# A change to a kernel

A Trainium2 kernel in Tile. Each change is traced through the code before it is run; then its result is given, and at the end why.

## The inputs

From the reference program:

~~~python
D_MODEL = 2048
BATCH = 1
SEQ = 256
DEPTH = 1
PLE_DIM = 256
D_FF = 5632
DIFF_HEADS = 8
DIFF_HEAD_DIM = 64
DIFF_V_DIM = 2 * DIFF_HEAD_DIM
DIFF_WIDTH = DIFF_HEADS * 2 * DIFF_HEAD_DIM
HGRN_HEADS = 8
HGRN_K = 128
HGRN_V = 128
HGRN_WIDTH = HGRN_HEADS * HGRN_K
HGRN_CHUNK = 64
Q_BLOCK = 128
REL_BUCKETS = 32
REL_MAX_DIST = 128
N_IN = 3 * DIFF_WIDTH + 4 * HGRN_WIDTH + 2 * D_MODEL
EPS = 1e-6
kernel_name = "hybrid_diffattn_hgrn2_macaron_block"
_drawn_inputs = setup_inputs
def setup_inputs(seed: int = 0) -> dict:
    key = jax.random.key(seed)
    ks = jax.random.split(key, 32)
    def nrm(k, shape, scale):
        return jax.random.normal(k, shape, jnp.float32) * scale
    def gain(k, shape):
        return 1.0 + 0.1 * jax.random.normal(k, shape, jnp.float32)
    L = DEPTH
    return {
        'x': nrm(ks[0], (BATCH, SEQ, D_MODEL), 1.0),
        'p': nrm(ks[1], (L, BATCH, SEQ, PLE_DIM), 1.0),
        'ffn1_norm': gain(ks[2], (L, D_MODEL)),
        'ffn1_w_gate': nrm(ks[3], (L, D_MODEL, D_FF), D_MODEL ** -0.5),
        'ffn1_w_up': nrm(ks[4], (L, D_MODEL, D_FF), D_MODEL ** -0.5),
        'ffn1_w_down': nrm(ks[5], (L, D_FF, D_MODEL), D_FF ** -0.5),
        'mix_norm': gain(ks[6], (L, D_MODEL)),
        'w_in': nrm(ks[7], (L, D_MODEL, N_IN), D_MODEL ** -0.5),
        'q_norm': gain(ks[8], (L, DIFF_HEAD_DIM)),
        'k_norm': gain(ks[9], (L, DIFF_HEAD_DIM)),
        'lambda_q1': nrm(ks[10], (L, DIFF_HEAD_DIM), 0.1),
        'lambda_k1': nrm(ks[11], (L, DIFF_HEAD_DIM), 0.1),
        'lambda_q2': nrm(ks[12], (L, DIFF_HEAD_DIM), 0.1),
        'lambda_k2': nrm(ks[13], (L, DIFF_HEAD_DIM), 0.1),
        'diff_subln': gain(ks[14], (L, DIFF_V_DIM)),
        'rel_bias': nrm(ks[15], (REL_BUCKETS, DIFF_HEADS), 0.5),
        'hgrn_lb_logits': nrm(ks[16], (L + 1, HGRN_WIDTH), 0.5),
        'hgrn_norm': gain(ks[17], (L, HGRN_V)),
        'w_branch_a': nrm(ks[18], (L, DIFF_WIDTH, D_MODEL), DIFF_WIDTH ** -0.5),
        'w_branch_b': nrm(ks[19], (L, HGRN_WIDTH, D_MODEL), HGRN_WIDTH ** -0.5),
        'w_out': nrm(ks[20], (L, D_MODEL, D_MODEL), D_MODEL ** -0.5),
        'ffn2_norm': gain(ks[21], (L, D_MODEL)),
        'ffn2_w_gate': nrm(ks[22], (L, D_MODEL, D_FF), D_MODEL ** -0.5),
        'ffn2_w_up': nrm(ks[23], (L, D_MODEL, D_FF), D_MODEL ** -0.5),
        'ffn2_w_down': nrm(ks[24], (L, D_FF, D_MODEL), D_FF ** -0.5),
        'ple_gate_norm': gain(ks[25], (L, D_MODEL)),
        'w_ple_gate': nrm(ks[26], (L, D_MODEL, D_MODEL), D_MODEL ** -0.5),
        'w_ple_proj': nrm(ks[27], (L, PLE_DIM, D_MODEL), PLE_DIM ** -0.5),
        'ple_post_norm': gain(ks[28], (L, D_MODEL)),
    }
def setup_inputs(seed=0):
    import zlib
    import numpy as np
    out = dict(_drawn_inputs(seed))
    spreads = {}
    factors = {'lambda_q1': 200.0,
     'hgrn_lb_logits': 3.654,
     'ple_gate_norm': 3.434,
     'lambda_q2': 60.696,
     'lambda_k2': 26.336}
    for name, (base, spread) in spreads.items():
        noise = np.random.default_rng([zlib.crc32(name.encode()), seed]).standard_normal(out[name].shape)
        drawn = base * np.exp(spread * noise) if base else spread * noise
        out[name] = __import__('jax').numpy.asarray(drawn.astype(out[name].dtype))
    for name, factor in factors.items():
        out[name] = (out[name] * factor).astype(out[name].dtype)
    return out
~~~

## The kernel

This version passes the check below. Parts that the changes do not touch are left out, as marked.

~~~python
import math
from contextlib import ExitStack
import numpy as np
import concourse.bass as bass
import concourse.tile as tile
from concourse import mybir
from concourse._compat import with_exitstack
F32 = mybir.dt.float32
F32R = mybir.dt.float32r
BF16 = mybir.dt.bfloat16
I32 = mybir.dt.int32
AF = mybir.ActivationFunctionType
ALU = mybir.AluOpType
AX = mybir.AxisListType
PSUM = bass.MemoryType.PSUM
DRAM = bass.MemoryType.DRAM
P = 128
SEQ = 256
NT = SEQ // P
D = 2048
KD = D // P
DFF = 5632
NH = 8
HD = 64
VD = 128
PLE = 256
NB = 512
HALF = NB // 2
EPS = 1e-6
BUCKETS = 32
MAX_DIST = 128
NEG = -1e30
LAMBDA_INIT = 0.8 - 0.6 * math.exp(-0.3 * 0)
TOEP = 384
LEVELS = [1, 2, 4, 8, 16, 32, 64]
G_FFN1, G_MIX, G_FFN2, G_PLE = range(4)
S_Q, S_K, S_SUB, S_HG = range(4)
AHEAD = 3
WARM = 10
@with_exitstack
def block_kernel(ctx: ExitStack, tc: tile.TileContext, a: dict, out: bass.AP):
    nc = tc.nc
    ctx.enter_context(tc.manual_schedule())
    base = ctx.enter_context(tc.tile_pool(name="base", bufs=1))
    wp = ctx.enter_context(tc.tile_pool(name="wp", bufs=4))
    psA = ctx.enter_context(tc.tile_pool(name="psA", bufs=4, space=PSUM))
    psT = ctx.enter_context(tc.tile_pool(name="psT", bufs=2, space=PSUM))
    psM = ctx.enter_context(tc.tile_pool(name="psM", bufs=2, space=PSUM))
    dr = ctx.enter_context(tc.tile_pool(name="dr", bufs=1, space=DRAM))
    uid = [0]
    def T(pool, shape, tag, dt=F32, **kw):
        uid[0] += 1
        return pool.tile(shape, dt, tag=tag, name=f"{tag}_{uid[0]}", **kw)
    def tcol(tt):
        return slice(tt * P, (tt + 1) * P)
    def ccol(c):
        return slice(c * NB, (c + 1) * NB)
    plan = []
    def add(w, chunks, groups):
        plan.extend((w, c, g) for c in chunks for g in range(groups))
    KG, FG, HG = KD // 2, DFF // P // 2, NH // 2
    MIX = ["q0", "k0", "v0", "q1", "k1", "v1", "i0", "i1", "a0", "f0", "o0", "f1", "o1", "g0", "g1", "a1", "a2", "a3"]
    FIRST = {"q": 0, "k": 2, "v": 4, "o": 6, "f": 8, "i": 10, "g": 12, "a": 14, "b": 18}
    add("gu1", range(DFF // HALF), KG)
    add("down1", range(D // NB), FG)
    for m in MIX:
        add("w_in", [FIRST[m[0]] + int(m[1])], KG)
    add("w_a", range(4), HG)
    for c in range(4):
        add("w_in", [FIRST["b"] + c], KG)
        add("w_b", [c], HG)
    add("w_out", range(4), KG)
    add("gu2", range(DFF // HALF), KG)
    add("down2", range(D // NB), FG)
    for c in (0, 1):
        add("w_pg", [c], KG)
        add("w_pp", [2 * c, 2 * c + 1], 1)
    add("w_pg", [2, 3], KG)
    at = [0]
    ready = {}
    before_prep = {}
    def prep(n):
        if n >= len(plan):
            return
        if n in before_prep:
            before_prep[n]()
        w, c, g = plan[n]
        raw = T(wp, [P, 2, NB], "raw", bufs=5)
        wh = T(wp, [P, 2, NB], "wh", F32R)
        wl = T(wp, [P, 2, NB], "wl", F32R)
        parts = [slice(0, 1), slice(1, 2)] if n == 0 else [slice(0, 2)]
        for ks in parts:
            nc.sync.dma_start(raw[:, ks, :], a[w][c, g][:, ks, :])
        for ks in parts:
            nc.scalar.copy(wh[:, ks, :], raw[:, ks, :])
            nc.vector.tensor_tensor(wl[:, ks, :], raw[:, ks, :], wh[:, ks, :].bitcast(F32), op=ALU.subtract)
        ready[n] = (wh, wl)
    tasks = []
    owed = [False]
    def spawn(task):
        alive = next(task, "end") != "end"
        if owed[0]:
            advance()
        if alive:
            tasks.append(task)
    def advance():
        owed[0] = False
        for t in list(tasks):
            if next(t, "end") == "end":
                tasks.remove(t)
    def drain():
        while tasks:
            advance()
    WHOLE = slice(0, NB)
    def group(n, act, last, dsts):
        AH, AL = act
        wh, wl = ready[n]
        for k2 in range(2):
            kt = 2 * plan[n][2] + k2
            for dst, tt, cols in dsts:
                hi, lo = AH[:, kt, tcol(tt)], AL[:, kt, tcol(tt)]
                nc.tensor.matmul(dst, hi, wh[:, k2, cols], start=(kt == 0), stop=False)
                nc.tensor.matmul(dst, hi, wl[:, k2, cols], start=False, stop=False)
                nc.tensor.matmul(dst, lo, wh[:, k2, cols], start=False, stop=(kt == last))
    def stream(w, c, groups, act, dsts, held=0):
        for g in range(groups - held):
            n = at[0]
            assert plan[n] == (w, c, g), (plan[n], w, c, g)
            if owed[0]:
                advance()
            prep(n + AHEAD)
            group(n, act, 2 * groups - 1, dsts)
            at[0] += 1
            owed[0] = True
            if g < groups - 1:
                advance()
    def product(w, c, groups, act):
        acc = [T(psA, [P, NB], "acc") for _ in range(NT)]
        stream(w, c, groups, act, [(acc[tt], tt, WHOLE) for tt in range(NT)])
        return acc
    def last_product(w, c, groups, act):
        dsts = [(T(psA, [P, NB], "acc"), 0, WHOLE)]
        for cols in (slice(0, HALF), slice(HALF, NB)):
            dsts.append((T(psM, [P, NB], "ms")[:, :HALF], 1, cols))
        stream(w, c, groups, act, dsts, AHEAD)
        for d in dsts:
            for i in range(AHEAD):
                group(at[0] + i, act, 2 * groups - 1, [d])
            yield d
    def split(H, L, src, gain=None):
        if gain is None:
            nc.scalar.copy(H, src)
            nc.vector.tensor_tensor(L, src, H.bitcast(F32), op=ALU.subtract)
        else:
            nc.scalar.activation(H, src, AF.Copy, scale=gain)
            nc.vector.scalar_tensor_tensor(L, src, gain, H.bitcast(F32), op0=ALU.mult, op1=ALU.subtract)
    def inv_rms(ss, n, count, tag):
        m = T(base, [P, n], tag + "m", bufs=2)
        nc.vector.tensor_scalar(m, ss, 1.0 / count, EPS, op0=ALU.mult, op1=ALU.add)
        r = T(base, [P, n], tag + "r", bufs=4)
        nc.gpsimd.tensor_tensor(r, m, neghalf[:, :n], op=ALU.pow)
        return r
    def row_rms(ss4):
        ss = T(base, [P, NT], "ss", bufs=2)
        nc.vector.tensor_reduce(ss, ss4, axis=AX.X, op=ALU.add)
        return inv_rms(ss, NT, D, "row")
    def square_sum(dst, src):
        junk = T(base, [P, NB], "junk", bufs=2)
        nc.scalar.activation(junk, src, AF.Square, accum_out=dst)
    def two_k_tiles(src_of, H, L, kt, gain=None):
        tp = T(psT, [P, 2, SEQ], "tp")
        for i in range(2):
            for tt in range(NT):
                nc.tensor.transpose(tp[:, i, tcol(tt)], src_of(tt, kt + i), ident)
        if gain is None:
            split(H[:, kt : kt + 2, :], L[:, kt : kt + 2, :], tp)
        else:
            for i in range(2):
                split(H[:, kt + i, :], L[:, kt + i, :], tp[:, i, :], gain[:, kt + i : kt + i + 1])
    def transposes(src, n=4, order=None):
        tp = T(psT, [P, 4, P], "tp")
        for i in range(n):
            nc.tensor.transpose(tp[:, i, :], src[:, i * P : (i + 1) * P], ident if order is None else order)
        return tp
    def new_act():
        return T(base, [P, KD, SEQ], "AH", F32R), T(base, [P, KD, SEQ], "AL", F32R)
    def new_ss4():
        return T(base, [P, NT, 4], "ss4", bufs=2)
    def residual(acc, c, scale, ss4, act, gain, done=None):
        for tt in range(NT):
            nc.vector.scalar_tensor_tensor(
                x[:, tt, ccol(c)], acc[tt], scale, x[:, tt, ccol(c)], op0=ALU.mult, op1=ALU.add
            )
            square_sum(ss4[:, tt, c : c + 1], x[:, tt, ccol(c)])
        yield
        for k in (0, 2):
            two_k_tiles(lambda tt, kt: x[:, tt, kt * P : (kt + 1) * P], act[0], act[1], 4 * c + k, gain)
            if k == 0:
                yield
        if done is not None:
            done(row_rms(ss4))
    rs = [None]
    def set_rs(r):
        rs[0] = r
    def ffn(gu, down, act, gain_next):
        with tc.tile_pool(name=gu, bufs=1) as fp:
            hH = T(fp, [P, DFF // P, SEQ], "hH", F32R)
            hL = T(fp, [P, DFF // P, SEQ], "hL", F32R)
            def hidden(acc, c):
                if c == 0 and rs[0] is None:
                    early = T(fp, [P, NT, NB], "early")
                    for tt in range(NT):
                        nc.scalar.copy(early[:, tt, :], acc[tt])
                    acc = [early[:, tt, :] for tt in range(NT)]
                while rs[0] is None:
                    yield
                h = []
                for tt in range(NT):
                    s = T(fp, [P, HALF], "s", bufs=2)
                    nc.scalar.activation(s, acc[tt][:, :HALF], AF.Silu, scale=rs[0][:, tt : tt + 1])
                    h.append(T(fp, [P, HALF], "h", bufs=4))
                    nc.vector.scalar_tensor_tensor(
                        h[tt], acc[tt][:, HALF:], rs[0][:, tt : tt + 1], s, op0=ALU.mult, op1=ALU.mult
                    )
                yield
                two_k_tiles(lambda tt, kt: h[tt][:, (kt - 2 * c) * P : (kt - 2 * c + 1) * P], hH, hL, 2 * c)
            for c in range(DFF // HALF):
                acc = product(gu, c, KG, act)
                spawn(hidden(acc, c))
            nact = new_act()
            ss4 = new_ss4()
            for c in range(D // NB):
                acc = product(down, c, FG, (hH, hL))
                spawn(residual(acc, c, 0.5, ss4, nact, gain_next, set_rs if c == 3 else None))
        return nact
    gains = T(base, [P, 4, KD], "gains")
    nc.sync.dma_start(gains, a["gains"])
    neghalf = T(base, [P, 16], "neghalf")
    nc.vector.memset(neghalf, -0.5)
    warm = T(base, [P, NB], "warm", BF16)
    nc.vector.memset(warm, 0.0)
    spin = T(psM, [P, NB], "ms")
    for _ in range(WARM):
        nc.tensor.matmul(spin, warm[:, :P], warm, start=True, stop=True)
    nc.scalar.activation(T(base, [P, 1], "one"), neghalf[:, 0:1], AF.Silu)
    smalls = T(base, [P, 5], "small")
    small, gsub = smalls[:, 0:4], smalls[:, 4:5]
    ident = T(base, [P, P], "ident")
    x = T(base, [P, NT, D], "x")
    ss4 = new_ss4()
    act = new_act()
    def load_xT(g):
        xT = T(base, [P, 2, SEQ], "junk", bufs=2)
        nc.sync.dma_start(xT, a["xT"][:, 2 * g : 2 * g + 2, :])
        for i in range(2):
            kt = 2 * g + i
            split(act[0][:, kt, :], act[1][:, kt, :], xT[:, i, :], gains[:, G_FFN1, kt : kt + 1])
    def load_x(tt, c):
        nc.sync.dma_start(x[:, tt, ccol(c)], a["x"][tcol(tt), ccol(c)])
    for g in range(KG):
        before_prep[g] = lambda g=g: load_xT(g)
        before_prep[KG + g] = lambda g=g: load_x(*divmod(g, 4))
    for n in range(AHEAD):
        prep(n)
    nc.scalar.dma_start(ident, a["ident"])
    nc.scalar.dma_start(small, a["small"])
    def first_sums():
        for _ in range(KG):
            yield
        for tt in range(NT):
            for c in range(4):
                square_sum(ss4[:, tt, c : c + 1], x[:, tt, ccol(c)])
                yield
        set_rs(row_rms(ss4))
    spawn(first_sums())
    act = ffn("gu1", "down1", act, gains[:, G_MIX])
    mid = ctx.enter_context(ExitStack())
    mp = mid.enter_context(tc.tile_pool(name="mid", bufs=1))
    GA = T(mp, [P, NT, D], "GA")
    V = T(mp, [P, NT, NH * VD], "V")
    yaH = T(mp, [P, NH, SEQ], "yaH", F32R)
    yaL = T(mp, [P, NH, SEQ], "yaL", F32R)
    nc.vector.tensor_scalar(gsub, small[:, S_SUB : S_SUB + 1], 1.0 - LAMBDA_INIT, None, op0=ALU.mult)
    def mix(m):
        return product("w_in", FIRST[m[0]] + int(m[1]), KG, act)
    def rcol(tt):
        return rs[0][:, tt : tt + 1]
    def spread(r, groups, width):
        return r.rearrange("p (g o) -> p g o", o=1).to_broadcast([P, groups, width])
    def copy_scaled(acc, dst, c):
        for tt in range(NT):
            nc.scalar.activation(dst[:, tt, ccol(c)], acc[tt], AF.Copy, scale=rcol(tt))
        yield
    def gate(acc, dst, c):
        for tt in range(NT):
            nc.scalar.activation(dst[:, tt, ccol(c)], acc[tt], AF.Sigmoid, scale=rcol(tt))
        yield
    def branch_input(y, H, L, gain):
        for k in range(0, NH, 2):
            tp = T(psT, [P, 2, SEQ], "tp")
            for i in range(2):
                for tt in range(NT):
                    nc.tensor.transpose(tp[:, i, tcol(tt)], y[:, tt, (k + i) * P : (k + i + 1) * P], ident)
            split(H[:, k : k + 2, :], L[:, k : k + 2, :], tp, gain)
            yield
    with tc.tile_pool(name="att", bufs=1) as ap:
# ... lines 307 to 312 left out
        def make_bias():
# ... lines 314 to 327 left out
            toep = dr.tile([NH, TOEP], F32, tag="toep", name="toep")
# ... lines 329 to 340 left out
        have = set()
        def normed(acc, dst, c, gain, key):
            rr = []
            for tt in range(NT):
# ... lines 345 to 364 left out
        PARTS = ((0, slice(0, SEQ), slice(0, SEQ)), (1, slice(SEQ, 3 * P), slice(P, SEQ)))
# ... lines 366 to 456 left out
    sgp = mid.enter_context(tc.tile_pool(name="sgp", bufs=1))
    SG = T(sgp, [P, NT, NH * VD], "SG")
    with tc.tile_pool(name="hg", bufs=1) as hp:
# ... lines 460 to 466 left out
        def lower_bound():
            yield
            nc.vector.tensor_tensor(lmax, lb2[:, 0, :], lb2[:, 1, :], op=ALU.max)
            for r in range(2):
                nc.vector.tensor_tensor(lb2[:, r, :], lb2[:, r, :], lmax, op=ALU.subtract)
            nc.scalar.activation(lb2, lb2, AF.Exp)
            nc.vector.tensor_tensor(lmax, lb2[:, 0, :], lb2[:, 1, :], op=ALU.add)
            nc.vector.reciprocal(lmax, lmax)
            nc.vector.tensor_tensor(lb, lb2[:, 0, :], lmax, op=ALU.mult)
            nc.vector.tensor_scalar(omlb, lb, -1.0, 1.0, op0=ALU.mult, op1=ALU.add)
        def silu(acc, tt, dst):
            nc.scalar.activation(dst, acc[tt], AF.Sigmoid, scale=rcol(tt))
            nc.vector.scalar_tensor_tensor(dst, acc[tt], rcol(tt), dst, op0=ALU.mult, op1=ALU.mult)
# ... lines 480 to 493 left out
        def query(acc, g, q, then):
            t = [T(hp, [P, NB], "tok", bufs=2) for _ in range(NT)]
            for tt in range(NT):
                silu(acc, tt, t[tt])
            yield
            for tt in range(NT):
                nc.scalar.copy(q[:, :, tt, :], transposes(t[tt]))
                yield
            yield from then
        def silu_og(acc, c):
            for tt in range(NT):
                silu(acc, tt, SG[:, tt, ccol(c)])
            yield
        def halves(t, m):
            return t.rearrange("p h t (b u m) -> p (h t b) u m", u=2, m=m)
        def scores(f, k, q, A, off):
# ... lines 510 to 517 left out
            S = T(hp, [P, 4, NT, P], "S")
# ... lines 519 to 576 left out
        def recurrence(g, f, k, q):
            A = T(hp, [P, 4, NT, P], "A", bufs=2)
            off = T(hp, [P, 4, P], "off", bufs=2)
            yield from scores(f, k, q, A, off)
            scored[g] = (A, off)
            busy[0] = False
        scored = {}
        busy = [False]
        def start_recurrence(g, f, k, q):
            while busy[0]:
                yield
            busy[0] = True
            yield from recurrence(g, f, k, q)
        spawn(lower_bound())
        fkq = {}
        for g in range(2):
            fkq[g] = tuple(T(hp, [P, 4, NT, P], n, bufs=2) for n in "fkq")
        spawn(forget(acc_f0, 0, fkq[0][0], fkq[0][1]))
        for m in MIX[10:]:
            acc = mix(m)
            c = int(m[1])
            if m[0] == "f":
                spawn(forget(acc, c, fkq[c][0], fkq[c][1]))
            elif m[0] == "o":
                spawn(query(acc, c, fkq[c][2], start_recurrence(c, *fkq[c])))
            elif m[0] == "g":
                spawn(silu_og(acc, c))
            else:
                spawn(gate(acc, GA, c))
        def finish():
            for g in range(2):
                while g not in scored:
                    yield
                yield from outputs(*scored[g], g)
        spawn(finish())
        def branch_a(acc, c):
            for tt in range(NT):
                nc.vector.tensor_tensor(GA[:, tt, ccol(c)], GA[:, tt, ccol(c)], acc[tt], op=ALU.mult)
            yield
        for c in range(4):
            acc = product("w_a", c, HG, (yaH, yaL))
            spawn(branch_a(acc, c))
        drain()
    with tc.tile_pool(name="mrg", bufs=1) as gp:
        ybH = T(gp, [P, NH, SEQ], "ybH", F32R)
        ybL = T(gp, [P, NH, SEQ], "ybL", F32R)
        mH = T(gp, [P, KD, SEQ], "mH", F32R)
        mL = T(gp, [P, KD, SEQ], "mL", F32R)
        gb = [T(gp, [P, NB], f"gb{tt}") for tt in range(NT)]
        def gate_b(acc):
            for tt in range(NT):
                nc.scalar.activation(gb[tt], acc[tt], AF.Sigmoid, scale=rcol(tt))
            yield
        def branch_b(acc, c):
            for tt in range(NT):
                nc.vector.tensor_tensor(gb[tt], gb[tt], acc[tt], op=ALU.mult)
                nc.vector.tensor_tensor(GA[:, tt, ccol(c)], GA[:, tt, ccol(c)], gb[tt], op=ALU.add)
            yield
            for k in (0, 2):
                two_k_tiles(lambda tt, kt: GA[:, tt, kt * P : (kt + 1) * P], mH, mL, 4 * c + k)
                if k == 0:
                    yield
        spawn(branch_input(SG, ybH, ybL, small[:, S_HG : S_HG + 1]))
        for c in range(4):
            spawn(gate_b(mix(f"b{c}")))
            acc = product("w_b", c, HG, (ybH, ybL))
            spawn(branch_b(acc, c))
        act = new_act()
        ss4 = new_ss4()
        for c in range(4):
            acc = product("w_out", c, KG, (mH, mL))
            spawn(residual(acc, c, 1.0, ss4, act, gains[:, G_FFN2], set_rs if c == 3 else None))
    mid.close()
    act = ffn("gu2", "down2", act, gains[:, G_PLE])
    with tc.tile_pool(name="ple", bufs=1) as pp:
        pT = T(pp, [P, 2, SEQ], "pT")
        nc.gpsimd.dma_start(pT, a["pT"])
        gpost = T(pp, [P, D], "gpost")
        nc.gpsimd.dma_start(gpost, a["ple_post"].partition_broadcast(P))
        pact = (T(pp, [P, 2, SEQ], "pH", F32R), T(pp, [P, 2, SEQ], "pL", F32R))
        pg = T(pp, [P, NT, D], "pg")
        pss = new_ss4()
        pr = [None]
        def split_p():
            yield
            split(*pact, pT)
        def embed(acc, c):
            for tt in range(NT):
                square_sum(pss[:, tt, c : c + 1], acc[tt])
                nc.vector.tensor_tensor(pg[:, tt, ccol(c)], acc[tt], gpost[:, ccol(c)], op=ALU.mult)
            if c == 3:
                r = row_rms(pss)
                yield
                yield
                for tt in range(NT):
                    nc.vector.tensor_scalar(pg[:, tt, :], pg[:, tt, :], r[:, tt : tt + 1], None, op0=ALU.mult)
                pr[0] = r
            yield
        def finish_chunk(dsts, c, queue):
            o = []
            for acc, tt, cols in dsts:
                o.append(T(pp, [P, NB], "o", bufs=4)[:, : cols.stop - cols.start])
                nc.scalar.activation(o[-1], acc, AF.Sigmoid, scale=rcol(tt))
            while pr[0] is None:
                yield
            for t, (_, tt, cols) in zip(o, dsts):
                xs = slice(c * NB + cols.start, c * NB + cols.stop)
                nc.vector.tensor_tensor(t, t, pg[:, tt, xs], op=ALU.mult)
                nc.vector.tensor_tensor(t, t, x[:, tt, xs], op=ALU.add)
                queue.dma_start(out[tcol(tt), xs], t)
        def gate_chunk(c):
            acc = product("w_pg", c, KG, act)
            spawn(finish_chunk([(acc[tt], tt, WHOLE) for tt in range(NT)], c, nc.gpsimd))
        spawn(split_p())
# ... lines 691 to 698 left out
def _blocks(w):
    k, n = w.shape
    return np.ascontiguousarray(w.reshape(k // (2 * P), 2, P, n // NB, NB).transpose(3, 0, 2, 1, 4))
def _gate_up(gate, up):
    k, n = gate.shape
    both = np.stack([gate.reshape(k, n // HALF, HALF), up.reshape(k, n // HALF, HALF)], axis=2)
    return _blocks(both.reshape(k, 2 * n))
def _feature_major(w):
    n, m = w.shape
    return np.ascontiguousarray(w.reshape(n // P, P, m).transpose(1, 0, 2))
def _buckets(dist):
    n = np.maximum(dist, 0)
    exact = BUCKETS // 2
    nf = np.maximum(n, 1).astype(np.float32)
    large = exact + (
        np.log(nf / np.float32(exact)) / np.float32(math.log(MAX_DIST / exact)) * np.float32(BUCKETS - exact)
    ).astype(np.int32)
    return np.where(n < exact, n, np.minimum(large, BUCKETS - 1))
def _constants():
    j = np.arange(TOEP)
    dist = SEQ - 1 - j
    hot = np.zeros((BUCKETS + 1, TOEP), np.float32)
    ok = dist >= 0
    hot[_buckets(dist)[ok], j[ok]] = 1.0
    hot[BUCKETS, ~ok] = NEG
    s = np.arange(P)[:, None]
    t = np.arange(64)[None, :]
    masks = np.stack([(s // (2 * m) == t // m) & (s % (2 * m) < m) for m in LEVELS], axis=1).astype(np.int32)
    return hot, masks
def _layout(v):
# ... lines 729 to 732 left out
    gains = np.stack([v[n][0].reshape(KD, P).T for n in ("ffn1_norm", "mix_norm", "ffn2_norm", "ple_gate_norm")], axis=1)
    small = np.stack(
        [np.tile(v["q_norm"][0], 2), np.tile(v["k_norm"][0], 2), v["diff_subln"][0], v["hgrn_norm"][0]], axis=1
    )
    return {
        "xT": _feature_major(f(x.T)),
        "x": f(x),
        "pT": _feature_major(f(v["p"][0, 0].T)),
        "gains": f(gains),
        "small": f(small),
        "ident": np.eye(P, dtype=np.float32),
        "flip": f(np.eye(P, dtype=np.float32)[::-1]),
        "rel_bias": f(v["rel_bias"]),
        "onehot": hot,
        "masks": masks,
        "lambdas": f(np.stack([v[n][0] for n in ("lambda_q1", "lambda_q2", "lambda_k1", "lambda_k2")])),
        "lb": f(v["hgrn_lb_logits"].reshape(2, NH, P).transpose(2, 0, 1)),
        "ple_post": f(v["ple_post_norm"][0]),
        "gu1": _gate_up(v["ffn1_w_gate"][0], v["ffn1_w_up"][0]),
        "down1": _blocks(v["ffn1_w_down"][0]),
        "w_in": _blocks(v["w_in"][0]),
        "w_a": _blocks(v["w_branch_a"][0]),
        "w_b": _blocks(v["w_branch_b"][0]),
        "w_out": _blocks(v["w_out"][0]),
        "gu2": _gate_up(v["ffn2_w_gate"][0], v["ffn2_w_up"][0]),
        "down2": _blocks(v["ffn2_w_down"][0]),
        "w_pg": _blocks(v["w_ple_gate"][0]),
        "w_pp": _blocks(v["w_ple_proj"][0]),
    }
def build(arrays):
    import concourse.bacc as bacc
    nc = bacc.Bacc("TRN2", target_bir_lowering=False, num_devices=1)
    aps = {
        n: nc.dram_tensor(f"in_{n}", w.shape, mybir.dt.from_np(w.dtype), kind="ExternalInput").ap()
        for n, w in arrays.items()
    }
    out = nc.dram_tensor("out_y", (SEQ, D), F32, kind="ExternalOutput").ap()
    with tile.TileContext(nc) as tc:
        block_kernel(tc, aps, out)
    return nc
def kernel(**inputs):
    from concourse.bass_utils import run_bass_kernel_spmd
    arrays = _layout(inputs)
    nc = build(arrays)
    r = run_bass_kernel_spmd(nc, [{f"in_{n}": w for n, w in arrays.items()}], core_ids=[0])
    return r.results[0]["out_y"].reshape(1, SEQ, D)
~~~

## The check

Each version is built for the chip and then run in the instruction-level simulator with its race detector on. The run must end, and the outputs must be finite and agree with the reference within bounds. A version can fail by a data race, a semaphore race, a deadlock, NaN or inf, wrong values, a read of memory that it has not written, or a refusal by the build. The simulator fills memory that was never written with NaN and refuses most reads of bytes that still belong to an earlier tile. Tile gives a tile its slot at its first write; tiles of one tag take their slots in the order in which the code first writes them, while other ready work may be reordered; a deadlock over slots is found when the kernel is built.

## Change 1, to the kernel above

~~~diff
--- before.py
+++ after.py
@@ -37,6 +37,10 @@
 S_Q, S_K, S_SUB, S_HG = range(4)
 AHEAD = 3
 WARM = 10
+BANK = {"P2": "C11", "P1": "C12", "P7": "C22", "P6": "C12", "P5": "C12", "P4": "C21", "P3": "C12"}
+SEVEN = ["P2", "P1", "P7", "P6", "P5", "P4", "P3"]
+KS = 4
+HALVES = [(0, 12), (12, 22)]
 @with_exitstack
 def block_kernel(ctx: ExitStack, tc: tile.TileContext, a: dict, out: bass.AP):
     nc = tc.nc
@@ -58,11 +62,27 @@
     plan = []
     def add(w, chunks, groups):
         plan.extend((w, c, g) for c in chunks for g in range(groups))
-    KG, FG, HG = KD // 2, DFF // P // 2, NH // 2
+    KG, HG = KD // 2, NH // 2
     MIX = ["q0", "k0", "v0", "q1", "k1", "v1", "i0", "i1", "a0", "f0", "o0", "f1", "o1", "g0", "g1", "a1", "a2", "a3"]
     FIRST = {"q": 0, "k": 2, "v": 4, "o": 6, "f": 8, "i": 10, "g": 12, "a": 14, "b": 18}
-    add("gu1", range(DFF // HALF), KG)
-    add("down1", range(D // NB), FG)
+    late = set()
+    def add_ffn(gu, down):
+        for part, (c0, c1) in enumerate(HALVES):
+            for c in range(c0, c1, 2):
+                first = [(gu, c, g) for g in range(KS // 2, KG)]
+                seven = [(gu, c, p) for p in SEVEN]
+                second = [(gu, c + 1, g) for g in range(KS // 2, KG)]
+                if c == 0:
+                    late.update(range(len(plan), len(plan) + 2 * KG))
+                    order = first[:AHEAD]
+                    for p, g in zip(seven[:3], first[AHEAD:]):
+                        order += [p, g]
+                    order += seven[3:5] + [second[0], seven[5], second[1], seven[6]] + second[2:]
+                else:
+                    order = [i for two in zip(seven, first) for i in two] + seven[-1:] + second
+                plan.extend(order)
+            plan.extend((down, c, g) for c in range(D // NB) for g in range(c0, c1))
+    add_ffn("gu1", "down1")
     for m in MIX:
         add("w_in", [FIRST[m[0]] + int(m[1])], KG)
     add("w_a", range(4), HG)
@@ -70,8 +90,7 @@
         add("w_in", [FIRST["b"] + c], KG)
         add("w_b", [c], HG)
     add("w_out", range(4), KG)
-    add("gu2", range(DFF // HALF), KG)
-    add("down2", range(D // NB), FG)
+    add_ffn("gu2", "down2")
     for c in (0, 1):
         add("w_pg", [c], KG)
         add("w_pp", [2 * c, 2 * c + 1], 1)
@@ -79,12 +98,53 @@
     at = [0]
     ready = {}
     before_prep = {}
+    fpool = [None]
+    sraw = {}
+    def load_four(w, c):
+        r = sraw[w, c] = {}
+        for name, cc, g in (("B21", c, 1), ("B22", c + 1, 1), ("B12", c + 1, 0), ("B11", c, 0)):
+            r[name] = T(fpool[0], [P, 2, NB], "four", bufs=4)
+            nc.sync.dma_start(r[name], a[w][cc, g])
+    def prep_seven(n):
+        w, c, p = plan[n]
+        r = sraw[w, c]
+        def halve(src):
+            sh = T(fpool[0], [P, 2, NB], "sh", F32R, bufs=2)
+            sl = T(fpool[0], [P, 2, NB], "sl", F32R, bufs=2)
+            split(sh, sl, src)
+            ready[n] = (sh, sl)
+        def minus(dst, x, y):
+            nc.vector.tensor_tensor(dst, x, y, op=ALU.subtract)
+        if p == "P2":
+            halve(r["B21"])
+            r["T3"] = T(fpool[0], [P, 2, NB], "sum")
+            minus(r["T3"], r["B22"], r["B12"])
+        elif p == "P1":
+            halve(r["B11"])
+            minus(r["B12"], r["B12"], r["B11"])
+        elif p == "P7":
+            halve(r["T3"])
+            r["T2"] = T(fpool[0], [P, 2, NB], "sum")
+            minus(r["T2"], r["B22"], r["B12"])
+        elif p == "P6":
+            halve(r["T2"])
+        elif p == "P5":
+            halve(r["B12"])
+            minus(r["T2"], r["B21"], r["T2"])
+        elif p == "P4":
+            halve(r["T2"])
+        else:
+            halve(r["B22"])
     def prep(n):
         if n >= len(plan):
             return
         if n in before_prep:
-            before_prep[n]()
+            for do in before_prep[n]:
+                do()
         w, c, g = plan[n]
+        if g in SEVEN:
+            prep_seven(n)
+            return
         raw = T(wp, [P, 2, NB], "raw", bufs=5)
         wh = T(wp, [P, 2, NB], "wh", F32R)
         wl = T(wp, [P, 2, NB], "wl", F32R)
@@ -112,31 +172,82 @@
         while tasks:
             advance()
     WHOLE = slice(0, NB)
-    def group(n, act, last, dsts):
-        AH, AL = act
+    def three(dst, hi, lo, wh, wl, first, last, again=False):
+        nc.tensor.matmul(dst, hi, wh, start=first, stop=False, skip_group_check=again)
+        nc.tensor.matmul(dst, hi, wl, start=False, stop=False, skip_group_check=again)
+        nc.tensor.matmul(dst, lo, wh, start=False, stop=last, skip_group_check=again)
+    def group(n, act, first, last, dsts):
+        AH, AL, k0 = act[:3]
         wh, wl = ready[n]
         for k2 in range(2):
             kt = 2 * plan[n][2] + k2
             for dst, tt, cols in dsts:
-                hi, lo = AH[:, kt, tcol(tt)], AL[:, kt, tcol(tt)]
-                nc.tensor.matmul(dst, hi, wh[:, k2, cols], start=(kt == 0), stop=False)
-                nc.tensor.matmul(dst, hi, wl[:, k2, cols], start=False, stop=False)
-                nc.tensor.matmul(dst, lo, wh[:, k2, cols], start=False, stop=(kt == last))
-    def stream(w, c, groups, act, dsts, held=0):
-        for g in range(groups - held):
-            n = at[0]
-            assert plan[n] == (w, c, g), (plan[n], w, c, g)
-            if owed[0]:
+                hi, lo = AH[:, kt - k0, tcol(tt)], AL[:, kt - k0, tcol(tt)]
+                three(dst, hi, lo, wh[:, k2, cols], wl[:, k2, cols], first and k2 == 0, last and k2 == 1)
+    def begin(item):
+        n = at[0]
+        assert plan[n] == item, (plan[n], item)
+        if owed[0]:
+            advance()
+        for m in (n + AHEAD - 1, n + AHEAD):
+            if m < len(plan) and (m < n + AHEAD) == (m in late and plan[m][2] in SEVEN):
+                prep(m)
+        at[0] += 1
+        owed[0] = True
+        return n
+    def stream(w, c, groups, act, dsts, held=0, g0=0):
+        for g in range(g0, g0 + groups - held):
+            n = begin((w, c, g))
+            group(n, act, g == g0, g == g0 + groups - 1, dsts)
+            if g < g0 + groups - 1:
                 advance()
-            prep(n + AHEAD)
-            group(n, act, 2 * groups - 1, dsts)
-            at[0] += 1
-            owed[0] = True
-            if g < groups - 1:
+    def pair(w, c, act, copies, done):
+        banks, opened, left = {}, set(), {}
+        for n in range(at[0], at[0] + len(SEVEN) + KG * 2 - KS):
+            cc, g = plan[n][1:]
+            for b in [BANK[g]] if g in SEVEN else ["C11", "C21"] if cc == c else ["C12", "C22"]:
+                left[b] = left.get(b, 0) + 1
+        def bank(b):
+            if b not in banks:
+                banks[b] = T(psA, [P, NB], "acc")
+            left[b] -= 1
+            first = b not in opened
+            opened.add(b)
+            return banks[b], first, left[b] == 0
+        while left:
+            item = plan[at[0]]
+            n = begin(item)
+            cc, g = item[1:]
+            if g in SEVEN:
+                dst, first, last = bank(BANK[g])
+                ZH, ZL = act[3:]
+                wh, wl = ready[n]
+                z = int(g[1]) - 1
+                for k2 in range(2):
+                    three(dst, ZH[:, z, k2, :], ZL[:, z, k2, :], wh[:, k2, :], wl[:, k2, :],
+                          first and k2 == 0, (last or g in copies) and k2 == 1, BANK[g] in ("C12", "C22"))
+                if g in copies:
+                    copies[g](dst)
+            else:
+                both = [bank(b) for b in (("C11", "C21") if cc == c else ("C12", "C22"))]
+                AH, AL, k0 = act[:3]
+                wh, wl = ready[n]
+                for k2 in range(2):
+                    kt = 2 * g + k2
+                    for tt, (dst, first, last) in enumerate(both):
+                        hi, lo = AH[:, kt - k0, tcol(tt)], AL[:, kt - k0, tcol(tt)]
+                        three(dst, hi, lo, wh[:, k2, :], wl[:, k2, :], first and k2 == 0, last and k2 == 1, cc != c)
+            for names in (("C11", "C21"), ("C12", "C22")):
+                if all(left.get(b) == 0 for b in names):
+                    for b in names:
+                        del left[b]
+                    spawn(done[names](*[banks[b] for b in names]))
+                    break
+            else:
                 advance()
-    def product(w, c, groups, act):
+    def product(w, c, groups, act, g0=0):
         acc = [T(psA, [P, NB], "acc") for _ in range(NT)]
-        stream(w, c, groups, act, [(acc[tt], tt, WHOLE) for tt in range(NT)])
+        stream(w, c, groups, act, [(acc[tt], tt, WHOLE) for tt in range(NT)], g0=g0)
         return acc
     def last_product(w, c, groups, act):
         dsts = [(T(psA, [P, NB], "acc"), 0, WHOLE)]
@@ -145,7 +256,7 @@
         stream(w, c, groups, act, dsts, AHEAD)
         for d in dsts:
             for i in range(AHEAD):
-                group(at[0] + i, act, 2 * groups - 1, [d])
+                group(at[0] + i, act, False, i == AHEAD - 1, [d])
             yield d
     def split(H, L, src, gain=None):
         if gain is None:
@@ -182,8 +293,33 @@
         for i in range(n):
             nc.tensor.transpose(tp[:, i, :], src[:, i * P : (i + 1) * P], ident if order is None else order)
         return tp
-    def new_act():
-        return T(base, [P, KD, SEQ], "AH", F32R), T(base, [P, KD, SEQ], "AL", F32R)
+    def new_act(seven=False):
+        Z = len(SEVEN) * 2 * P
+        flat = [T(base, [P, Z + (KD - KS) * SEQ], n, F32R) for n in ("AH", "AL")]
+        if not seven:
+            return (*[f[:, : KD * SEQ].rearrange("p (k n) -> p k n", n=SEQ) for f in flat], 0)
+        rest = [f[:, Z:].rearrange("p (k n) -> p k n", n=SEQ) for f in flat]
+        return (*rest, KS, *[f[:, :Z].rearrange("p (z k n) -> p z k n", k=2, n=P) for f in flat])
+    def seven_inputs(act, lo, hi, only=None):
+        A = {"A11": lo[:, :, tcol(0)], "A21": lo[:, :, tcol(1)], "A12": hi[:, :, tcol(0)], "A22": hi[:, :, tcol(1)]}
+        def operand(p, src):
+            split(act[3][:, int(p[1]) - 1], act[4][:, int(p[1]) - 1], src)
+        def combined(p, name, x, y, op):
+            A[name] = T(base, [P, 2, P], "comb", bufs=2)
+            nc.vector.tensor_tensor(A[name], A[x], A[y], op=op)
+            operand(p, A[name])
+        operand("P2", A["A12"])
+        operand("P1", A["A11"])
+        combined("P7", "S3", "A11", "A21", ALU.subtract)
+        combined("P5", "S1", "A21", "A22", ALU.add)
+        combined("P6", "S2", "S1", "A11", ALU.subtract)
+        operand("P4", A["A22"])
+        combined("P3", "S4", "A12", "S2", ALU.subtract)
+    def scaled_pair(src, gain):
+        dst = T(base, [P, 2, SEQ], "junk", bufs=2)
+        for i in range(2):
+            nc.scalar.activation(dst[:, i, :], src[:, i, :], AF.Copy, scale=gain[:, i : i + 1])
+        return dst
     def new_ss4():
         return T(base, [P, NT, 4], "ss4", bufs=2)
     def residual(acc, c, scale, ss4, act, gain, done=None):
@@ -193,45 +329,107 @@
             )
             square_sum(ss4[:, tt, c : c + 1], x[:, tt, ccol(c)])
         yield
+        if c == 0 and act[2]:
+            both = []
+            for k in (0, 2):
+                tp = T(psT, [P, 2, SEQ], "tp")
+                for i in range(2):
+                    for tt in range(NT):
+                        nc.tensor.transpose(tp[:, i, tcol(tt)], x[:, tt, (k + i) * P : (k + i + 1) * P], ident)
+                both.append(scaled_pair(tp, gain[:, k : k + 2]))
+                yield
+            seven_inputs(act, *both)
+            return
         for k in (0, 2):
-            two_k_tiles(lambda tt, kt: x[:, tt, kt * P : (kt + 1) * P], act[0], act[1], 4 * c + k, gain)
+            two_k_tiles(
+                lambda tt, i: x[:, tt, (i + act[2]) * P : (i + act[2] + 1) * P],
+                act[0], act[1], 4 * c + k - act[2], gain[:, act[2] :],
+            )
             if k == 0:
                 yield
         if done is not None:
             done(row_rms(ss4))
+    def residual_part(acc, c, scale):
+        for tt in range(NT):
+            nc.vector.scalar_tensor_tensor(
+                x[:, tt, ccol(c)], acc[tt], scale, x[:, tt, ccol(c)], op0=ALU.mult, op1=ALU.add
+            )
+        yield
     rs = [None]
     def set_rs(r):
         rs[0] = r
     def ffn(gu, down, act, gain_next):
         with tc.tile_pool(name=gu, bufs=1) as fp:
-            hH = T(fp, [P, DFF // P, SEQ], "hH", F32R)
-            hL = T(fp, [P, DFF // P, SEQ], "hL", F32R)
-            def hidden(acc, c):
-                if c == 0 and rs[0] is None:
-                    early = T(fp, [P, NT, NB], "early")
-                    for tt in range(NT):
-                        nc.scalar.copy(early[:, tt, :], acc[tt])
-                    acc = [early[:, tt, :] for tt in range(NT)]
-                while rs[0] is None:
-                    yield
-                h = []
-                for tt in range(NT):
-                    s = T(fp, [P, HALF], "s", bufs=2)
-                    nc.scalar.activation(s, acc[tt][:, :HALF], AF.Silu, scale=rs[0][:, tt : tt + 1])
-                    h.append(T(fp, [P, HALF], "h", bufs=4))
-                    nc.vector.scalar_tensor_tensor(
-                        h[tt], acc[tt][:, HALF:], rs[0][:, tt : tt + 1], s, op0=ALU.mult, op1=ALU.mult
+            fpool[0] = fp
+            n0 = plan.index((gu, 0, SEVEN[0]))
+            for n in range(n0, len(plan)):
+                if plan[n][0] == gu and plan[n][2] == SEVEN[0]:
+                    before_prep.setdefault(n - AHEAD if n > n0 else at[0] + AHEAD, []).append(
+                        lambda c=plan[n][1]: load_four(gu, c)
                     )
-                yield
-                two_k_tiles(lambda tt, kt: h[tt][:, (kt - 2 * c) * P : (kt - 2 * c + 1) * P], hH, hL, 2 * c)
-            for c in range(DFF // HALF):
-                acc = product(gu, c, KG, act)
-                spawn(hidden(acc, c))
-            nact = new_act()
-            ss4 = new_ss4()
-            for c in range(D // NB):
-                acc = product(down, c, FG, (hH, hL))
-                spawn(residual(acc, c, 0.5, ss4, nact, gain_next, set_rs if c == 3 else None))
+            nact = ss4 = None
+            for part, (c0, c1) in enumerate(HALVES):
+                count = 2 * (HALVES[0][1] - HALVES[0][0])
+                hH = T(fp, [P, count, SEQ], "hH", F32R)
+                hL = T(fp, [P, count, SEQ], "hL", F32R)
+                def gated(gate, up, tt, s, h):
+                    nc.scalar.activation(s, gate, AF.Silu, scale=rs[0][:, tt : tt + 1])
+                    nc.vector.scalar_tensor_tensor(h, up, rs[0][:, tt : tt + 1], s, op0=ALU.mult, op1=ALU.mult)
+                def turn(h, k):
+                    two_k_tiles(lambda tt, kt: h[tt][:, (kt - k) * P : (kt - k + 1) * P], hH, hL, k)
+                def one(c):
+                    keep = {}
+                    def copy(name):
+                        def run(acc):
+                            keep[name] = T(fp, [P, NB], name, bufs=2 if name in ("p1", "p7") else 1)
+                            nc.scalar.copy(keep[name], acc)
+                            if name == "u2":
+                                nc.vector.tensor_tensor(keep["p7"], keep["p7"], keep["u2"], op=ALU.add)
+                        return run
+                    def plus(name, acc):
+                        nc.vector.tensor_tensor(keep[name], acc, keep[name], op=ALU.add)
+                        return keep[name]
+                    def left_chunk(c11, c21):
+                        o = [plus("p1", c11), plus("p7", c21)]
+                        yield
+                        while rs[0] is None:
+                            yield
+                        for tt in range(NT):
+                            gated(o[tt][:, :HALF], o[tt][:, HALF:], tt, o[tt][:, :HALF], o[tt][:, HALF:])
+                        yield
+                        turn([t[:, HALF:] for t in o], 2 * (c - c0))
+                    def right_chunk(c12, c22):
+                        e = T(fp, [P, NB], "e")
+                        if rs[0] is None:
+                            nc.scalar.copy(e, c12)
+                            c12 = e
+                        else:
+                            gated(c12[:, :HALF], c12[:, HALF:], 0, e[:, :HALF], e[:, HALF:])
+                        o = plus("u4", c22)
+                        yield
+                        while rs[0] is None:
+                            yield
+                        if c12 is e:
+                            gated(e[:, :HALF], e[:, HALF:], 0, e[:, :HALF], e[:, HALF:])
+                        gated(o[:, :HALF], o[:, HALF:], 1, o[:, :HALF], o[:, HALF:])
+                        yield
+                        yield
+                        turn([e[:, HALF:], o[:, HALF:]], 2 * (c - c0) + 2)
+                    pair(
+                        gu, c, act, {"P1": copy("p1"), "P7": copy("p7"), "P6": copy("u2"), "P5": copy("u4")},
+                        {("C11", "C21"): left_chunk, ("C12", "C22"): right_chunk},
+                    )
+                for c in range(c0, c1, 2):
+                    one(c)
+                if part:
+                    nact = new_act(False)
+                    ss4 = new_ss4()
+                for c in range(D // NB):
+                    acc = product(down, c, c1 - c0, (hH, hL, 2 * c0), c0)
+                    if part:
+                        spawn(residual(acc, c, 0.5, ss4, nact, gain_next, set_rs if c == 3 else None))
+                    else:
+                        spawn(residual_part(acc, c, 0.5))
         return nact
     gains = T(base, [P, 4, KD], "gains")
     nc.sync.dma_start(gains, a["gains"])
@@ -248,24 +446,37 @@
     ident = T(base, [P, P], "ident")
     x = T(base, [P, NT, D], "x")
     ss4 = new_ss4()
-    act = new_act()
+    act = new_act(True)
     def load_xT(g):
         xT = T(base, [P, 2, SEQ], "junk", bufs=2)
         nc.sync.dma_start(xT, a["xT"][:, 2 * g : 2 * g + 2, :])
         for i in range(2):
             kt = 2 * g + i
-            split(act[0][:, kt, :], act[1][:, kt, :], xT[:, i, :], gains[:, G_FFN1, kt : kt + 1])
+            split(act[0][:, kt - KS, :], act[1][:, kt - KS, :], xT[:, i, :], gains[:, G_FFN1, kt : kt + 1])
+    def load_seven():
+        both = []
+        for g in range(2):
+            xT = T(base, [P, 2, SEQ], "junk", bufs=2)
+            nc.sync.dma_start(xT, a["xT"][:, 2 * g : 2 * g + 2, :])
+            for i in range(2):
+                kt = 2 * g + i
+                nc.scalar.activation(xT[:, i, :], xT[:, i, :], AF.Copy, scale=gains[:, G_FFN1, kt : kt + 1])
+            both.append(xT)
+        seven_inputs(act, *both)
     def load_x(tt, c):
         nc.sync.dma_start(x[:, tt, ccol(c)], a["x"][tcol(tt), ccol(c)])
+    first_pair = plan.index(("gu1", 2, SEVEN[0]))
+    for g in range(KS // 2, KG):
+        before_prep[plan.index(("gu1", 0, g))] = [lambda g=g: load_xT(g)]
+    before_prep.setdefault(AHEAD, []).insert(0, load_seven)
     for g in range(KG):
-        before_prep[g] = lambda g=g: load_xT(g)
-        before_prep[KG + g] = lambda g=g: load_x(*divmod(g, 4))
+        before_prep.setdefault(first_pair - KG + g, []).append(lambda g=g: load_x(*divmod(g, 4)))
     for n in range(AHEAD):
         prep(n)
     nc.scalar.dma_start(ident, a["ident"])
     nc.scalar.dma_start(small, a["small"])
     def first_sums():
-        for _ in range(KG):
+        for _ in range(first_pair - KG):
             yield
         for tt in range(NT):
             for c in range(4):
@@ -614,7 +825,7 @@
                 nc.vector.tensor_tensor(GA[:, tt, ccol(c)], GA[:, tt, ccol(c)], acc[tt], op=ALU.mult)
             yield
         for c in range(4):
-            acc = product("w_a", c, HG, (yaH, yaL))
+            acc = product("w_a", c, HG, (yaH, yaL, 0))
             spawn(branch_a(acc, c))
         drain()
     with tc.tile_pool(name="mrg", bufs=1) as gp:
@@ -639,12 +850,12 @@
         spawn(branch_input(SG, ybH, ybL, small[:, S_HG : S_HG + 1]))
         for c in range(4):
             spawn(gate_b(mix(f"b{c}")))
-            acc = product("w_b", c, HG, (ybH, ybL))
+            acc = product("w_b", c, HG, (ybH, ybL, 0))
             spawn(branch_b(acc, c))
-        act = new_act()
+        act = new_act(True)
         ss4 = new_ss4()
         for c in range(4):
-            acc = product("w_out", c, KG, (mH, mL))
+            acc = product("w_out", c, KG, (mH, mL, 0))
             spawn(residual(acc, c, 1.0, ss4, act, gains[:, G_FFN2], set_rs if c == 3 else None))
     mid.close()
     act = ffn("gu2", "down2", act, gains[:, G_PLE])
@@ -653,13 +864,13 @@
         nc.gpsimd.dma_start(pT, a["pT"])
         gpost = T(pp, [P, D], "gpost")
         nc.gpsimd.dma_start(gpost, a["ple_post"].partition_broadcast(P))
-        pact = (T(pp, [P, 2, SEQ], "pH", F32R), T(pp, [P, 2, SEQ], "pL", F32R))
+        pact = (T(pp, [P, 2, SEQ], "pH", F32R), T(pp, [P, 2, SEQ], "pL", F32R), 0)
         pg = T(pp, [P, NT, D], "pg")
         pss = new_ss4()
         pr = [None]
         def split_p():
             yield
-            split(*pact, pT)
+            split(*pact[:2], pT)
         def embed(acc, c):
             for tt in range(NT):
                 square_sum(pss[:, tt, c : c + 1], acc[tt])
@@ -761,7 +972,7 @@
     }
 def build(arrays):
     import concourse.bacc as bacc
-    nc = bacc.Bacc("TRN2", target_bir_lowering=False, num_devices=1)
+    nc = bacc.Bacc("TRN2", target_bir_lowering=False, num_devices=1, dynamic_dma_scratch_size=4096)
     aps = {
         n: nc.dram_tensor(f"in_{n}", w.shape, mybir.dt.from_np(w.dtype), kind="ExternalInput").ap()
         for n, w in arrays.items()
~~~

### Trace

1. The diff in order.
 - Constants: `BANK`, `SEVEN`, `KS`, `HALVES`.
 - Plan: `add_ffn` orders 19 items per chunk pair, and `late` marks each FFN's first 16.
 - Weights: `load_four` and `prep_seven` use tags four (4), sh/sl (2), sum (1); `before_prep` becomes lists.
 - PE: `three`, `group`, `begin`, `stream`, `pair` (four psA banks).
 - Activations: `new_act` is flat with 4864 columns; `seven_inputs` uses comb (2); `scaled_pair` uses junk (2).
 - `residual` is rebased by `act[2]`; `residual_part` is new.
 - `ffn` runs in halves with tags hH, hL, p1, p7, u2, u4, e.
 - The head gets `load_seven` and shifted x loads; other callers pass 3-tuples; DMA scratch is 4096.

2. Does the algebra give the product? `seven_inputs`: S3=A11-A21, S1=A21+A22, S2=S1-A11, S4=A12-S2. `prep_seven`: T3=B22-B12 with the original B12. Then B12 becomes T1=B12-B11, T2=B22-T1, and last T2=B21-T2, the negated T4.
 - C12 bank: P1 (copied as p1), +P6 (copied as u2=P1+P6), +P5 (copied as u4), +P3. That is complete.
 - C22: P7 plus u4. C11: P2 plus p1.
 - C21: P4, already negated, plus p7+u2.
 All four match the seven-product identity.

3. Do ordinary groups pollute a copied partial? For c=0 the order is g2,g3,g4,P2,g5,P1,g6,P7,g7,P6,P5,s2,P4,s3,P3,s4..s7. C12 and C22 get only seven-items until P5, whose copy precedes s2. In other pairs `second` starts after P3. `if name == "u2"` needs p7, and P7 precedes P6. Clean.

4. Bank counts. The range is 7+16-4=19 items. C11 gets 1+6, C21 1+6, C12 4+6, C22 1+6. Only the first use gives start=True, so later matmuls add, because the has_written bits stay set after a stop, as the Trainium skill's PSUM page says. Each bank is its own 2 KiB tile; the ACT copy and the next matmul touch the same tile, so Tile orders them. Deleted names give None, not 0, so neither spawn repeats.

5. Is anything prepared twice or never? `begin(n)` prepares n+2 only if it is a late seven-item, and n+3 only if it is not. Item 3 is prepared at begin(1), 5 and 6 at begin(3), 9 at begin(7), 10 and 11 at begin(8), 12 and 13 at begin(10), 14 and 15 at begin(12). Each happens once, in order. For gu2 starting at s, s..s+2 are ordinary items prepared before the pool opens; P2 at s+3 is prepared at begin(s+1), inside it. Its `load_four` key is `at[0] + AHEAD`=s+3, so it runs first.

6. Slots of sh/sl, two each. Early case: P7 is prepared at begin(5), and P2's matmul was item 3. P6 at begin(7) follows P1 at 5; P5 at begin(8) follows P7 at 7; P4 at begin(10) follows P6 at 9; P3 at begin(12) follows P5 at 10. Steady case: positions 0,2,4,6,8,10,12 with lookahead 3, so P7 comes at begin(1), after P2's item 0. No wait points at a later matmul.

7. Slots of four and sum. Offset 16 of a pair loads the next four; P3's halve, the last reader of B22, is prepared at offset 12. T3 is read before T2 takes the one sum slot; the next T3 comes after P4's halve.

8. Could p1, p7, u4 or e deadlock? `first_sums` is advanced once before item 0 and once per item. Eleven yields, then sums after items 10..17, and `set_rs` in the advance after item 18. Right_chunk of pair 0 has copied C12 to e already and turns within about four advances, near item 23. Pair 2's u4 is first written at item 27. p1 and p7 have two slots and u2's only reader is the add beside it. The next e comes at the pair's end. The banks are read on first entry of each task, so psA frees before the next pair.

9. Are x parts loaded before `square_sum`? Key 11+i is prepared by begin(9+i) at the latest, except key 11 at begin(8): keys 12 and 13 at begin(10), 14 and 15 at begin(12), 18 at begin(15). Sum i comes after item 10+i, so every load is emitted first.

10. Junk and comb. `load_seven` holds both junk tiles, with no other junk allocation between. In `residual` c=0 of w_out the two scaled tiles live across yields; another `square_sum` there would need a held slot. It comes only after product 1, eight groups later; the task needs three advances. comb: S3 slot 0, S1 slot 1, S2 over read S3, S4 over S1 once S2 and P5 have read it. Closed.

11. Indices. Z=7*2*128=1792 and 12*256=3072 give 4864, above 4096. `kt - k0` starts at 0 for g2. `residual` subtracts `act[2]` in the destination and adds it back in the source and gain. Down part 0 reads hH 0..23, part 1 kt 24..43 minus 24. All were written by `turn`: the last right_chunk turns four advances into down, and its group comes last, index 11 or 9. hH's single slot is rewritten only after part 0's down matmuls. `residual_part` adds 0.5 times part 0 to x; part 1 adds the rest and then squares.

12. Space per partition, known FFN tiles. Base: AH and AL 38912, x 16384, junk 4096, comb 2048, warm 1024, ident 512, gains 256, small ones about 500: about 63700. wp: 20480+16384+16384=53248. fp: hH and hL 49152, four 16384, sh and sl 16384, sum 4096, p1 and p7 8192, u2, u4 and e 6144: 100352. The total is about 217300. Per the Trainium skill's SBUF page, 224 KiB less the descriptor scratch; at 4096 scratch that is 225280, leaving about 8 KB. Base tiles in left-out lines are unknown. The mid phase grows 8192 but gains 12288 from the scratch.

13. Does the smaller scratch hurt the gpsimd DMAs? The visible ones move 128 to 256 long rows each. Those in `make_bias` are left out and not guessed at; the Trainium skill does not say what ring size they need.

14. Legality and callers. DVE ops have at most one PSUM tensor input (`plus`, `gated`); F32R operands come from `split` or, for `wh` and `wl`, from `prep`; GpSimd receives no PSUM. `last_product` passes first=False for held groups, whose start was in `stream`. w_a, w_b, w_out and pact carry 0 as third entry, and `split(*pact[:2], pT)` matches.

15. Weighing. No traced fault remains. The riskiest new access is the mid-accumulation copy of C12: the order P5 before s2 keeps it clean, and the shared tile dependency orders it against the matmuls. The remaining risks are the reduced scratch and unseen base tiles. The forecast is a pass.

Verdict before the run: it passes the check (chance of passing: 80 in 100).

### Result

The version passed the check. It also gave the right result on a Trainium2 chip.

## Why change 1 passed

A near version deadlocked:

~~~text
DeadlockException: Deadlock detected!
Tile sh_68_349 (needed by I-351, InstTensorCopy from kernel.py::258) is waiting for a slot of tag 'sh' of pool 'gu1' (bufs=2); all of that tag's slots are held by sh_62_317, sh_66_332.
Tile four_87_418 (needed by I-419, InstDMACopy from kernel.py::103) is waiting for a slot of tag 'four' of pool 'gu1' (bufs=4); all of that tag's slots are held by four_33_177, four_84_412, four_85_414, four_86_416.
If the tiles on a line above must be live at the same time, raise bufs= for their tag or give some of them another tag.
  line 982, in kernel: nc = build(arrays)
  line 976, in build: with tile.TileContext(nc) as tc:
~~~

From that version to this one (the hunks that bear on the fault; 4 others are left out):

~~~diff
--- before.py
+++ after.py
@@ -66,4 +66,5 @@
     MIX = ["q0", "k0", "v0", "q1", "k1", "v1", "i0", "i1", "a0", "f0", "o0", "f1", "o1", "g0", "g1", "a1", "a2", "a3"]
     FIRST = {"q": 0, "k": 2, "v": 4, "o": 6, "f": 8, "i": 10, "g": 12, "a": 14, "b": 18}
+    late = set()
     def add_ffn(gu, down):
         for part, (c0, c1) in enumerate(HALVES):
@@ -71,11 +72,14 @@
                 first = [(gu, c, g) for g in range(KS // 2, KG)]
                 seven = [(gu, c, p) for p in SEVEN]
+                second = [(gu, c + 1, g) for g in range(KS // 2, KG)]
                 if c == 0:
-                    lead, first = first[:AHEAD], first[AHEAD:]
-                    plan.extend(lead)
-                for i, p in enumerate(seven):
-                    plan.append(p)
-                    plan.extend(first[i : i + 1])
-                plan.extend((gu, c + 1, g) for g in range(KS // 2, KG))
+                    late.update(range(len(plan), len(plan) + 2 * KG))
+                    order = first[:AHEAD]
+                    for p, g in zip(seven[:3], first[AHEAD:]):
+                        order += [p, g]
+                    order += seven[3:5] + [second[0], seven[5], second[1], seven[6]] + second[2:]
+                else:
+                    order = [i for two in zip(seven, first) for i in two] + seven[-1:] + second
+                plan.extend(order)
             plan.extend((down, c, g) for c in range(D // NB) for g in range(c0, c1))
     add_ffn("gu1", "down1")
@@ -186,5 +190,7 @@
         if owed[0]:
             advance()
-        prep(n + AHEAD)
+        for m in (n + AHEAD - 1, n + AHEAD):
+            if m < len(plan) and (m < n + AHEAD) == (m in late and plan[m][2] in SEVEN):
+                prep(m)
         at[0] += 1
         owed[0] = True
~~~

The tightest place is tag `sh` with two slots in the first chunk pair. In the near version `prep(n + AHEAD)` made every weight three items early, and P6, P5, P4, P3 were items 9, 10, 11, 12. P3's split was therefore emitted before P6's matmuls. Its ScalarE copy needed the slot that P5's operand held. The `u2` copy of P6's bank stood behind it on ScalarE, and P5's matmuls, which write the same C12 bank, had to wait for that copy. The cycle is P3's split, P5's matmuls, `u2` copy.

The message names `sh_68_349`, held by `sh_62_317` and `sh_66_332`. The numbering fits P3, P5 and P4: besides P5's own `sl`, two tiles, likely C22's `acc` and `p7`, lie between the last two, and only P4's `sl` lies between `sh_66` and `sh_68`. The `four` line likely follows, since P3's split reads B22. The message names the slots; the cycle through `u2` comes from the code.

The passing order puts s2 before P4 and s3 before P3, and `late` makes seven-items two ahead. P3, item 14, is made at `begin(12)`, after P5's matmuls at item 10 and both copies. The rule is that, under `tc.manual_schedule()`, the freeing matmul may not depend on an instruction written behind the slot's waiter on the waiter's engine. Here `tc.manual_schedule()` makes ScalarE issue its instructions in the order in which the kernel wrote them.

The trace in hindsight. The forecast was right. Step 6 decided it: each early `sh` slot is freed by a matmul emitted before the split that needs it (P7 at 7 before P5, P6 at 9 before P4, P5 at 10 before P3). It did not name the `u2` copy.

Step 8 is false in "within about four advances, near item 23": `right_chunk` turns on its third resume, after item 21. Step 11 is false in "turns four advances into down": it is three. Neither changes the outcome.

Steps 12 and 13 left unseen base tiles and `make_bias` DMAs open. The pass settles that the space and the 4096 scratch suffice, in the simulator and, for this result, on the chip.

To carry over. When operands are made ahead into few slots while partial sums are copied out on the same engine, list that engine's queue and check that the matmul freeing each slot needs no copy queued behind the waiting split.
